# A change to a kernel

A Trainium2 kernel in raw Bass. Each change is traced through the code before it is run; then its result is given, and at the end why.

## The inputs

From the reference program:

~~~python
D_MODEL = 2048
BATCH = 1
SEQ = 256
DEPTH = 1
N_BRANCH = 4
BRANCH_WIDTH = D_MODEL // 4
LRU_WIDTH = BRANCH_WIDTH
LRU_BLOCKS = 8
LRU_BLOCK_DIM = LRU_WIDTH // LRU_BLOCKS
LRU_CONV = 4
LRU_C = 8.0
POOL_WIDTH = BRANCH_WIDTH
POOL_WINDOWS = (2, 4, 8, 16)
POOL_GROUPS = 4
POOL_GROUP_DIM = POOL_WIDTH // POOL_GROUPS
SCONV_WIDTH = BRANCH_WIDTH
SCONV_K = 3
ATTN_HEADS = 8
HEAD_DIM = BRANCH_WIDTH // ATTN_HEADS
ATTN_WIDTH = ATTN_HEADS * HEAD_DIM
Q_BLOCK = 128
D_FF = 4 * D_MODEL
EPS = 1e-6
IN_SIZES = (LRU_WIDTH, POOL_WIDTH, 3 * SCONV_WIDTH, 3 * ATTN_WIDTH, ATTN_HEADS, N_BRANCH * D_MODEL)
N_IN = sum(IN_SIZES)
MIX_WIDTH = D_MODEL // 2
N_BRANCHES = 3
CHUNK = 128
GM_WIDTH = MIX_WIDTH
GM_GROUP_CH = 128
GM_GROUPS = GM_WIDTH // GM_GROUP_CH
S5_WIDTH = MIX_WIDTH
S5_GROUP_CH = 16
S5_GROUPS = S5_WIDTH // S5_GROUP_CH
S5_STATE = 64
DT_MIN = 1e-3
DT_MAX = 1e-1
SB_WIDTH = MIX_WIDTH
SB_HEAD_DIM = 128
SB_HEADS = SB_WIDTH // SB_HEAD_DIM
SB_BLOCK = 128
def setup_inputs(seed=0):
    out = dict(first_inputs(seed))
    for name, value in second_inputs(seed + 1).items():
        if name != "x":
            out[name + "_2"] = value
    return out
def setup_inputs(seed=0):
    import zlib
    import numpy as np
    out = dict(_drawn_inputs(seed))
    spreads = {}
    factors = {'lru_br': 32.478,
     'lru_bi': 22.932,
     'q_norm_g': 4.41,
     'k_norm_g': 4.533,
     'norm1_g_2': 2.731,
     'b_gate_2': 4.159,
     'gm_norm_g_2': 8.0,
     'gm_b_s_2': 3.024,
     's5_lambda_re_2': 64.0,
     's5_lambda_im_2': 64.0,
     's5_log_dt_2': 64.0,
     's5_b_re_2': 64.0,
     's5_b_im_2': 64.0,
     's5_c_re_2': 64.0,
     's5_c_im_2': 64.0,
     's5_b_glu_2': 64.0,
     'norm2_g_2': 5.715}
    for name, (base, spread) in spreads.items():
        noise = np.random.default_rng([zlib.crc32(name.encode()), seed]).standard_normal(out[name].shape)
        drawn = base * np.exp(spread * noise) if base else spread * noise
        out[name] = __import__('jax').numpy.asarray(drawn.astype(out[name].dtype))
    for name, factor in factors.items():
        out[name] = (out[name] * factor).astype(out[name].dtype)
    return out
~~~

## The kernel

This version passes the check below. Parts that the changes do not touch are left out, as marked.

~~~python
import concourse.bass as bass
from concourse import mybir
from contextlib import ExitStack
F32 = mybir.dt.float32
F32R = mybir.dt.float32r
ACT = mybir.ActivationFunctionType
ALU = mybir.AluOpType
AX = mybir.AxisListType.X
P = 128
T = 256
NT = T // P
D = 2048
KD = D // P
CH = 512
UK = 2
NCH = D // CH
FF = 8192
NF = FF // CH
RING = 4
EPS = 1e-6
SL = 1024
NEG = -1.0e30
MODE = "both"
class Steps:
    def __init__(self, gen):
        self.gen = gen
        self.at = next(gen, None)
    def upto(self, p):
        while self.at is not None and self.at <= p:
            self.at = next(self.gen, None)
def build(nc, A, out):
    with ExitStack() as ctx:
# ... lines 33 to 35 left out
        def S(name):
            if name not in sems:
                sems[name] = ctx.enter_context(nc.semaphore(name))
            return sems[name]
# ... lines 40 to 45 left out
        with nc.sbuf_tensor("Z", [P, 2 * NY * T], F32) as Z:
# ... lines 47 to 50 left out
        G = sb("G", [P, 4 * SL])
        NA = 14
        W = sb("W", [P, NA * SL])
# ... lines 54 to 62 left out
        wf = sb("wf", [P, KD, 8])
        wfh = sb("wfh", [P, KD, 8], F32R)
        wfl = sb("wfl", [P, KD, 8], F32R)
        banks = ctx.enter_context(nc.psum_tensor("banks", [P, 8, CH], F32))
        PA = [[banks[:, 2 * b + t, :] for t in range(NT)] for b in range(2)]
        PU = [banks[:, 4 + t, :] for t in range(NT)]
        PT = [banks[:, 6 + t, :] for t in range(NT)]
# ... lines 70 to 77 left out
        s5_d, b_glu, gm_b, even = vA[:, 48:56], vA[:, 56:64], vA[:, 64:72], vA[:, 96:97]
# ... lines 79 to 83 left out
        odd = vec(1)
        nbr = vec(8)
        def slot(t, i, n=1):
            return t[:, SL * i:SL * (i + n)]
# ... lines 88 to 91 left out
        X = tok(slot(W, 0, 4), D)
        XN = tok(slot(W, 4, 4), D)
        GB = slot(W, 8, 2)
# ... lines 95 to 104 left out
        w_in, w_in2 = rows("w_in"), rows("w_in_2")
# ... lines 106 to 111 left out
        FCOL, GATE1, GATE2 = 4096, 4104, 6144
# ... lines 113 to 129 left out
        blocks = {"both": (1, 2), "first": (1,), "second": (2,)}[MODE]
        u0, ts0, down0, find = {}, {}, {}, {}
# ... lines 132 to 150 left out
        evict = {"act": S("acc_read_by_act"), "dve": S("acc_read_by_dve")}
        raw_in = [S(f"raw_in{i}") for i in range(RING)]
        hi_done, lo_done, used = S("whi_ready"), S("wlo_ready"), S("units_multiplied")
        ts_ready, ts_split = S("transposed"), S("transposes_split")
# ... lines 155 to 182 left out
        CT = [slot(Z, 8 + r).rearrange("p (i c) -> p i c", i=8) for r in range(2)]
        GW = slot(G, 3).rearrange("p (g c) -> p g c", g=8)
        BPAD = [slot(W, 4 + r) for r in range(2)]
        CPAD = [slot(W, 9 + r) for r in range(2)]
        BSRC = slot(Z, 10).rearrange("p (r j h) -> p r j h", r=2, j=32)
        CSRC = slot(Z, 4).rearrange("p (r i q) -> p r i q", r=2, i=8)
        GWSRC = slot(Z, 6).rearrange("p (g s) -> p g s", g=8)
        PLO = slot(Z, 11)[:, 0:256].rearrange("p (r k j) -> p r k j", r=2, k=4)
        PHI = slot(W, 13)[:, 768:1024].rearrange("p (r k j) -> p r k j", r=2, k=4)
        D_S, D_C, D_N = (slot(Z, 5)[:, 288 * i:288 * i + 288] for i in range(3))
# ... lines 193 to 205 stand in the diff
        MT_SRC = [(m, i) for m in (CPAD[0], CPAD[1], BPAD[0], BPAD[1], slot(Z, 6)) for i in range(2)]
        MT_DST = [slot(m, j)[:, CH * i:CH * i + CH] for m, j in ((Z, 8), (Z, 9), (Z, 2), (Z, 3), (G, 3)) for i in range(2)]
# ... lines 208 to 217 left out
        def bias_buf(n, k):
            if n == 0:
                return slot(W, 7, 2)[:, CH * k:CH * k + CH]
            return slot(W, 12)[:, CH * ((3 * n + k) % 2):CH * ((3 * n + k) % 2) + CH]
        def end_of(b, ch):
            return ch.u0 + ch.nu - u0[b, "a"]
# ... lines 224 to 230 stand in the diff
            def load(base, i, view):
                if not (isinstance(base, int) and base + i < RING):
# ... lines 233 to 243 stand in the diff
                    load(0, u0[b, "m"] + i, up[:, UK * i:UK * i + UK, 0:CH])
                with sp_.Fori(0, NF - 1) as j:
# ... lines 246 to 253 left out
            for t in range(NT):
                sp_.wait_ge(S("normed"), NT * 2 * NB + t + 1)
                sp_.dma_start(out[0, P * t:P * t + P, :], XN[:, t, :]).then_inc(S("out_written"), 16)
            sp_.wait_ge(S("out_written"), 16 * NT)
        @block.gpsimd
        def _(pool):
            count = [0]
            def chain(ins):
                count[0] += 1
                ins.then_inc(S("pool_chain"), 1)
                pool.wait_ge(S("pool_chain"), count[0])
            tt = nc.gpsimd.tensor_tensor
            gains = [A["norm_mix_g"][0], A["norm_mlp_g"][0], A["norm1_g_2"][0], A["norm2_g_2"][0]]
# ... lines 267 to 274 stand in the diff
            chain(nc.gpsimd.memset(va[96:128, :].rearrange("p (a b c) -> p a b c", b=2, c=16)[:, :, 0, :], 1.0))
            at = 0
# ... lines 277 to 284 left out
            pool.dma_start(vb[0:32, :], A["s5_lambda_re_2"][0].rearrange("(j g) p -> j (g p)", g=2)).then_inc(S("vectors_in"), 16)
            pool.dma_start(vb[32:64, :], A["s5_lambda_im_2"][0].rearrange("(j g) p -> j (g p)", g=2)).then_inc(S("vectors_in"), 16)
            pool.dma_start(ld[64:96, :], A["s5_log_dt_2"][0].rearrange("(j g) -> j g", g=2)).then_inc(S("vectors_in"), 16)
            for m, v in ((ident, 0.0), (UP, 1.0), (NLOW, -1.0), (CM, 0.0), (SM, 0.0), (S01, 1.0)):
                chain(nc.gpsimd.memset(m[:, :], v))
            for m, op, fill, base, step, cm in (
                    (ident, ALU.not_equal, 1.0, 0, -1, 1), (UP, ALU.is_ge, 0.0, 0, 1, -1),
                    (NLOW, ALU.is_ge, 0.0, 0, -1, 1), (CM, ALU.is_ge, NEG, 0, -1, 1),
                    (SM, ALU.is_gt, NEG, 0, 1, -1), (S01, ALU.is_gt, 0.0, 0, 1, -1)):
                chain(nc.gpsimd.affine_select(out=m[:, :], in_=m[:, :], compare_op=op, fill=fill, base=base,
# ... lines 295 to 301 stand in the diff
                bd = BD
                chain(nc.gpsimd.memset(slot(G, 0), 0.0))
                for w, name in enumerate(("lru_wr", "lru_wi")):
                    for half in range(2):
                        pool.dma_start(bd[64 * half:64 * half + 64, w, :, 64 * half:64 * half + 64],
                                       A[name][0].rearrange("(f a) i j -> a i f j", a=2)[half]).then_inc(S("small1_in"), 16)
                pool.dma_start(slot(G, 1)[:, 0:512].rearrange("p (g j) -> p g j", g=4),
                               A["pool_w"][0].rearrange("g i j -> i g j")).then_inc(S("small1_in"), 16)
# ... lines 310 to 315 left out
            def block2():
                pool.wait_ge(S("vA_ready"), 1)
                pool.wait_ge(used, u0[2, "a"])
                bsrc = BSRC
                for r, name in enumerate(("s5_b_re_2", "s5_b_im_2")):
                    pool.dma_start(bsrc[:, r], A[name][0].rearrange("(j g) p h -> (g p) j h", g=2)).then_inc(S("small2_in"), 16)
                csrc = CSRC
                for r, name in enumerate(("s5_c_re_2", "s5_c_im_2")):
                    pool.dma_start(csrc[:, r], A[name][0].rearrange("(i g) h q -> (g h) i q", i=8)).then_inc(S("small2_in"), 16)
                gw = GWSRC
                pool.dma_start(gw, A["gm_w_s_2"][0].rearrange("g t s -> t g s")).then_inc(S("small2_in"), 16)
# ... lines 327 to 389 stand in the diff
            def load_biases(lo, hi):
                for i in range(lo, hi):
                    if i >= 5:
                        g = find[(2, "gate", (i - 2) // 3, (i - 2) % 3)]
                        pool.wait_ge(evict["dve"], g.evicted)
                    load_bias(i // 3, i % 3)
            added = 0
            for bi_, b in enumerate(blocks):
# ... lines 398 to 402 left out
                pool.dma_start(X, XS[bi_ if NB > 1 else 0].rearrange("(t p) n -> p t n", p=P)).then_inc(S("x_in"), 16)
                for n in range(NCH):
                    order = [0, 1, 2, 3] if b == 1 else [2, 0, 1]
                    m = M[:, :, CH * n:CH * n + CH]
                    for k in order[1:]:
                        added += 1
                        pool.wait_ge(evict["dve"], find[(b, "prod", n, k)].evicted)
                        tt(m, m, TMP[added % 2], ALU.add).then_inc(S("tmp_added"), 1)
                        pool.wait_ge(S("tmp_added"), added)
                    if b == 2 and n + 1 < NCH:
                        load_biases(3 * n + 5, min(3 * n + 8, 12))
                pool.wait_ge(ts_split, ts0[b] + 16)
                load_gain(2 * bi_ + 1)
# ... lines 416 to 421 stand in the diff
        @block.scalar
        def _(act):
            st = {"hi": 0, "ts": 0, "norm": 0, "n": 0}
            def chain(ins):
                st["n"] += 1
                ins.then_inc(S("act_chain"), 1)
                act.wait_ge(S("act_chain"), st["n"])
# ... lines 429 to 439 left out
            def norm_scale(need):
                m = st["norm"]
                st["norm"] += 1
                act.wait_ge(*need)
                for t in range(NT):
                    a(XN[:, t, :], X[:, t, :], ACT.Square, accum_out=ss[:, t:t + 1]).then_inc(S("squares"), 1)
                act.wait_ge(S("mean_square"), m + 1)
                a(rs, rs, ACT.Sqrt).then_inc(S("root"), 1)
            def staged(ch, dst, f=ACT.Copy, **kw):
                act.wait_ge(used, ch.u0 + ch.nu)
                for t in range(NT):
                    ins = a(dst[:, t, :], PA[ch.n % 2][t], f, **kw)
                ins.then_inc(evict["act"], 1)
# ... lines 453 to 498 left out
            def copies(b):
                for n, (tag, t, q) in enumerate(TP[b]):
# ... lines 501 to 504 left out
                    scale = 128.0 ** -0.5 if tag[0] == "q" and b == 2 else 1.0
                    a(TDST[b][tag][:, :, P * t:P * t + P], TBANK[b].rearrange("p (f t) -> p f t", t=P),
# ... lines 507 to 513 stand in the diff
                chain(a(LE, LZ, ACT.Abs))
                a(LE, LE, ACT.Exp, scale=-1.0).then_inc(S("z_exp"), 1)
# ... lines 516 to 533 left out
            def pool_sconv():
                for h in range(2):
                    yield PMQ[h] + 2
                    act.wait_ge(S("pool_mm"), h + 1)
                    for g in range(2):
                        ins = a(P_P[:, 2 * h + g, :], PU[1][:, T * g:T * g + T], scale=pscale[:, 2 * h + g:2 * h + g + 1])
                    ins.then_inc(S("pool_scaled"), 1)
                act.wait_ge(S("pool_scaled"), 2)
                a(YH[:, 4:8, :], P_P).then_inc(S("y_hi11"), 1)
                yield 83
                act.wait_ge(S("sconv_ready"), 1)
                a(YH[:, 8:12, :], S_Y).then_inc(S("y_hi12"), 1)
            def attn1():
# ... lines 547 to 551 left out
                for h in range(8):
# ... lines 553 to 562 left out
                    if h >= 2:
                        act.wait_ge(S("attn_mm"), h - 1)
                    a(PTB[h % 2], PT[0][:, 0:3 * P]).then_inc(S("pT_ready"), 1)
                    if h % 2:
                        yield q0 + 8
# ... lines 568 to 585 stand in the diff
                    a(MT_DST[n], PT[1]).then_inc(S("s5_mT_copied"), 1)
                yield S5Q + 74
                act.wait_ge(S("s5_y"), 8)
                a(GS, GS, ACT.Gelu_apprx_tanh).then_inc(S("s5_g"), 1)
                act.wait_ge(S("s5_g"), 1)
                a(YH[:, 8:16, :], GS).then_inc(S("s5_g_hi"), 1)
            def attn2():
                for h in range(8):
                    q0 = HQ2 + 6 * h
                    yield q0 + 2
                    act.wait_ge(S("z_mm"), h + 1)
                    if h:
                        act.wait_ge(S("tri_mm"), h)
                    chain(a(A_E, PT[0][:, 0:384], ACT.Abs))
                    chain(a(A_E, A_E, ACT.Exp, scale=-1.0))
                    a(A_E, A_E, ACT.Ln, bias=1.0).then_inc(S("ln_ready"), 1)
                    yield q0 + 5
                    act.wait_ge(S("tri_mm"), h + 1)
                    if h:
                        act.wait_ge(S("sb_mm"), h)
                    a(A_W, PT[0][:, 0:384], ACT.Exp).then_inc(S("sb_w"), 1)
                    yield q0 + 8
                    act.wait_ge(S("sb_mm"), h + 1)
                    a(YH[:, 16 + h, :], PT[1][:, T:2 * T]).then_inc(S("y_hi22"), 1)
            def gmlp():
                yield GQ - 5
                act.wait_ge(S("s5_bu_read"), 32)
                act.wait_ge(evict["act"], find[(2, "gv", 1)].evicted)
                for t in range(NT):
                    a(banks[:, 4:6, :], GV[:, t, :].rearrange("p (a c) -> p a c", a=2), ACT.Square,
                      accum_out=ss[:, t:t + 1]).then_inc(S("gm_squares"), 1)
                    act.wait_ge(S("gm_squares"), t + 1)
                yield GQ - 2
                act.wait_ge(S("gm_ms"), 1)
                a(rs, rs, ACT.Sqrt).then_inc(S("gm_root"), 1)
                for n in range(4):
                    yield GQ + 10 + 2 * n
                    act.wait_ge(S("gm_T"), n + 1)
                    if n == 0:
                        act.wait_ge(S("sb_mm"), 8)
                    a(YH[:, 2 * n:2 * n + 2, :], PU[n % 2].rearrange("p (k t) -> p k t", t=T)).then_inc(S("y_hi20"), 1)
            def glu_out():
                for i in range(4):
                    yield n_a[2] + GLUQ[i] + 2
                    act.wait_ge(S("glu_T"), i + 1)
                    for kk in range(2):
                        f = 2 * i + kk
                        ins = a(SG[:, f, :], PT[i % 2][:, T * kk:T * kk + T], ACT.Sigmoid, bias=b_glu[:, f:f + 1])
                    ins.then_inc(S("glu_sig"), 1)
                yield n_a[2] + 17
                act.wait_ge(S("glu_y"), 1)
# ... lines 637 to 643 stand in the diff
                a(dst, PT[q % 2].rearrange("p (k t) -> p k t", t=T)).then_inc(S("ts_hi"), 1)
            def mlp(b):
                H0 = ts0[b] + 24
                def split_pair(j, r):
                    act.wait_ge(ts_ready, j * 2 + (H0 + r + 1))
                    a(YH[:, UK * r:UK * r + UK, :], PT[r].rearrange("p (k t) -> p k t", t=T)).then_inc(S("ts_hi"), 1)
# ... lines 650 to 684 left out
                split_pair(NF - 1, 0)
                split_pair(NF - 1, 1)
# ... lines 687 to 699 stand in the diff
                        g.upto(p_)
                for g in gens:
                    g.upto(10 ** 6)
                hi_upto(u0[b, "m"] + RING)
# ... lines 704 to 709 left out
        def _(dve):
            st = {"lo": 0, "norm": 0, "n": 0, "added": 0}
            tt, ts, stt = nc.vector.tensor_tensor, nc.vector.tensor_scalar, nc.vector.scalar_tensor_tensor
            def chain(ins):
                st["n"] += 1
                ins.then_inc(S("dve_chain"), 1)
                dve.wait_ge(S("dve_chain"), st["n"])
            def lo(base, i):
# ... lines 718 to 724 left out
            def split_lo(q, r, hi_, dst):
                dve.wait_ge(S("ts_hi"), q + 1)
                tt(dst, PT[r].rearrange("p (k t) -> p k t", t=T), hi_.bitcast(F32), ALU.subtract).then_inc(ts_split, 1)
            def norm():
                m = st["norm"]
                st["norm"] += 1
                dve.wait_ge(S("squares"), NT * (m + 1))
# ... lines 732 to 738 stand in the diff
                order = [0, 1, 2, 3] if b == 1 else [2, 0, 1]
                for ch in plan[b, "a"] + plan[b, "b"]:
# ... lines 741 to 743 left out
                    if ch.tag[0] == "gate":
                        yield end_of(b, ch) + 3
                        n, k = ch.tag[1:]
                        dve.wait_ge(used, ch.u0 + ch.nu)
                        dve.wait_ge(S(f"bias_in{k}"), 16 * (n + 1))
                        if n == 0:
                            dve.wait_ge(S("s5_state_ready"), 32)
                        for t in range(NT):
                            ins = tt(GT[k][:, t, :], acc[t], bias_buf(n, k), ALU.add)
                    elif ch.tag[0] == "prod":
                        yield end_of(b, ch) + 2
                        n, k = ch.tag[1:]
                        dve.wait_ge(used, ch.u0 + ch.nu)
                        if b == 1 and n > 0:
                            dve.wait_ge(evict["act"], find[(1, "gate", n, k)].evicted)
# ... lines 759 to 768 left out
                            ins = tt(dst[:, t, :], acc[t], GT[k][:, t, :], ALU.mult)
                    else:
# ... lines 771 to 784 stand in the diff
                tt(YL[:, kt:kt + n, :], src, YH[:, kt:kt + n, :].bitcast(F32), ALU.subtract).then_inc(yready(b, k), 1)
            def lru():
                yield 6
# ... lines 788 to 793 stand in the diff
                   fb.unsqueeze(1).to_broadcast([P, 2, 8]), ALU.add)
                ts(nbr, vA[:, 20:28], -1.0, None, ALU.mult)
# ... lines 796 to 807 left out
                ts(LS[:, 16:20], LS[:, 16:20], 8.0, None, ALU.mult).then_inc(S("log_f"), 1)
# ... lines 809 to 867 left out
            def sconv():
                yield 66
                dve.wait_ge(S("stage_copied"), 12)
                chain(tt(S_C, S_C, S_Y, ALU.mult))
                for f in range(4):
                    yield 67 + f
                    x, y = S_C[:, f, :], S_Y[:, f, :]
                    chain(ts(y, x, sconv_w[:, 8 + f:9 + f], None, ALU.mult))
                    for k in (1, 0):
                        s = 2 - k
                        chain(stt(y[:, s:T], x[:, 0:T - s], sconv_w[:, 4 * k + f:4 * k + f + 1], y[:, s:T], ALU.mult, ALU.add))
                yield 75
                dve.wait_ge(S("stage_copied"), 14)
                tt(S_Y, S_Y, S_B, ALU.mult).then_inc(S("sconv_ready"), 1)
                yield 85
                y_lo(1, 2, 8, 4, S_Y, 1)
            def attn1():
                for i, (m, f) in enumerate(((Q1, 1.0 / 8), (K1, 1.0))):
                    yield 12 + 8 * i
                    c = plan[1, "a"][i]
                    dve.wait_ge(evict["act"], c.evicted)
# ... lines 889 to 892 left out
                    ts(s16, s16, 1.0 / 64, EPS, ALU.mult, ALU.add).then_inc(S("qk_ms"), 1)
# ... lines 894 to 899 left out
                    tt(flat, flat, qg[:, i, :].unsqueeze(1).to_broadcast([P, 16, 64]), ALU.mult).then_inc(S("qk_normed"), 1)
                for h in range(8):
# ... lines 902 to 908 left out
                    ts(mx, mx, -1.0, None, ALU.mult).then_inc(S("row_max"), 1)
# ... lines 910 to 913 left out
                    ts(p_[:, 0:P], p_[:, 0:P], rsm[:, 0:1], None, ALU.mult)
                    ts(p_[:, P:3 * P], p_[:, P:3 * P], rsm[:, 1:2], None, ALU.mult).then_inc(S("p_ready"), 1)
                    if h % 2:
# ... lines 917 to 933 stand in the diff
                for k in range(8):
                    ts(D_S[:, 32 * k + 32:32 * k + 64], D_C[:, 32:64], float(1 << k), None, ALU.mult)
                chain(ts(D_S[:, 0:32], D_C[:, 32:64], 0.5, None, ALU.mult))
                magic = 1.5 * 2.0 ** 23
                chain(ts(D_N, D_S, 0.15915494309189535, magic, ALU.mult, ALU.add))
                chain(ts(D_N, D_N, magic, None, ALU.subtract))
# ... lines 940 to 949 stand in the diff
                    ins = nc.vector.tensor_copy(PHI[:, r], m[:, 160:288].rearrange("p (k j) -> p k j", k=4))
                ins.then_inc(S("powers_ready"), 1)
# ... lines 952 to 962 left out
                for dst, p, q, op in ((D_KR, D_R, D_I, ALU.add), (D_KI, D_I, D_R, ALU.subtract)):
                    tt(D_U, p, lam_re, ALU.mult)
# ... lines 965 to 970 stand in the diff
                b3 = BTMP.rearrange("p (j h) -> p j h", j=32)
                acc3 = slot(W, 6)[:, 0:512].rearrange("p (j h) -> p j h", j=32)
# ... lines 973 to 984 left out
                for j in range(32):
                    if j >= 7 and j % 4 == 3:
# ... lines 987 to 998 stand in the diff
                    tt(D1[:, 0], D1[:, 0], D2[:, 1], ALU.add)
                    chain(tt(D1[:, 1], D1[:, 1], D2[:, 0], ALU.subtract))
                    if j >= 2:
                        dve.wait_ge(S("s5_state_ready"), j - 1)
                    m = mag[:, j:j + 1].to_broadcast([P, T])
                    nc.vector.tensor_tensor_scan(ROT[j % 2][:, 0], m, D1[:, 0], 0.0, ALU.mult, ALU.add)
                    nc.vector.tensor_tensor_scan(ROT[j % 2][:, 1], m, D1[:, 1], 0.0, ALU.mult, ALU.add).then_inc(S("s5_r_ready"), 1)
                    dve.wait_ge(S("s5_r_ready"), j + 1)
                yield S5Q + 72
                skip(7)
            def skip(i):
                dve.wait_ge(S("s5_read"), 4 * i + 4)
                stt(GS[:, i, :], XI[:, i, :], s5_d[:, i:i + 1], PT[1][:, 0:T], ALU.mult, ALU.add).then_inc(S("s5_y"), 1)
            def attn2():
                for h in range(8):
                    q0 = HQ2 + 6 * h
                    yield q0 + 2
                    dve.wait_ge(S("ln_ready"), h + 1)
                    chain(stt(A_E, PT[0][:, 0:384], 0.0, A_E, ALU.max, ALU.add))
                    tt(A_E[:, 0:P], A_E[:, 0:P], S01[:, :], ALU.mult)
                    tt(A_E[:, 2 * P:3 * P], A_E[:, 2 * P:3 * P], S01[:, :], ALU.mult).then_inc(S("sp_ready"), 1)
                    yield q0 + 8
                    y_lo(2, 2, 16 + h, 1, PT[1][:, T:2 * T].unsqueeze(1), h + 1)
            def gmlp():
                yield S5Q + 75
                dve.wait_ge(S("s5_g_hi"), 1)
                tt(YL[:, 8:16, :], GS, YH[:, 8:16, :].bitcast(F32), ALU.subtract).then_inc(S("s5_g_split"), 1)
                yield GQ - 3
                dve.wait_ge(S("gm_squares"), 2)
                ts(rs, ss, 1.0 / 1024, EPS, ALU.mult, ALU.add).then_inc(S("gm_ms"), 1)
# ... lines 1029 to 1047 left out
            def glu_out():
                yield n_a[2] + 16
                dve.wait_ge(S("glu_sig"), 4)
                tt(GS, GS, SG, ALU.mult).then_inc(S("glu_y"), 1)
                yield n_a[2] + 18
                y_lo(2, 1, 8, 8, GS, 1)
# ... lines 1054 to 1116 left out
            ts(odd, even, -1.0, 1.0, ALU.mult, ALU.add).then_inc(S("vA_ready"), 1)
            dve.wait_ge(S("vA_ready"), 1)
            for b in blocks:
                lo_upto(u0[b, "a"] + RING)
                norm()
# ... lines 1122 to 1128 stand in the diff
                        g.upto(p_)
                lo_upto(u0[b, "m"] + RING - 1)
                for g in gens:
                    g.upto(10 ** 6)
# ... lines 1133 to 1139 left out
        def _(pe):
            st = {"norm": 0, "sb": 0, "s5_out": 0}
            def mm(out_, l, r, start=True, stop=True, **kw):
                return nc.tensor.matmul(out_, l, r, start=start, stop=stop, **kw)
# ... lines 1144 to 1166 left out
            def stage_transposes(b):
                stages = 0
                for n, (tag, t, q) in enumerate(TP[b]):
# ... lines 1170 to 1173 left out
                    else:
                        src = ST[stages // 2 % 2]
                        pe.wait_ge(evict["act"], find[(b, tag, 0) if b == 1 else (b,) + tag].evicted)
# ... lines 1177 to 1188 left out
            def lru():
# ... lines 1190 to 1199 left out
                pe.wait_ge(S("masks_ready"), 1)
                mm(PU[1][0:8, 0:T], LS[:, 0:8], UP[:, :])
                mm(PU[1][0:8, P:T], LS[:, 8:16], UP[:, 0:P], start=False, skip_group_check=True).then_inc(S("cum_mm"), 1)
# ... lines 1203 to 1209 stand in the diff
                    ins.then_inc(S("lru_mm"), 1)
                for h in range(2):
                    yield PMQ[h]
# ... lines 1213 to 1235 left out
            def attn1():
# ... lines 1237 to 1262 left out
            def s5():
                for n in range(10):
                    yield BQ[n]
                    src, i = MT_SRC[n]
                    if n:
                        pe.wait_ge(S("s5_mT_copied"), n)
                    pe.wait_ge(S("c_pad"), 1)
                    if n >= 4:
                        pe.wait_ge(S("b_pad"), 1)
                    if n >= 8:
                        pe.wait_ge(S("gm_w_tril"), 1)
                    for f in range(4):
                        ins = tr(PT[1][:, P * f:P * f + P], src[:, CH * i + P * f:CH * i + P * f + P])
                    ins.then_inc(S("s5_mT"), 1)
# ... lines 1277 to 1289 left out
            def s5_out():
                for j in range(32):
                    yield S5Q + 2 * j + 7
                    i, c = j // 4, 32 * (j % 4)
                    pe.wait_ge(S("s5_state_ready"), j + 1)
                    if j == 0:
                        pe.wait_ge(S("s5_mT_copied"), 10)
                    if j % 4 == 0 and i:
                        pe.wait_ge(S("s5_y"), i)
# ... lines 1299 to 1305 stand in the diff
            def attn2():
                z = PT[0]
                for h in range(8):
# ... lines 1309 to 1325 left out
                    mm(z[:, T:3 * P], ident[:, :], SM[:, :], **kw).then_inc(S("tri_mm"), 1)
                    yield q0 + 6
                    pe.wait_ge(S("sb_w"), h + 1)
                    pe.wait_ge(evict["act"], find[(2, "v", h // 4)].evicted)
# ... lines 1330 to 1338 left out
            def gmlp():
# ... lines 1340 to 1358 left out
            def glu_out():
                for i in range(4):
                    yield n_a[2] + GLUQ[i]
                    pe.wait_ge(evict["act"], find[(2, "glu", i // 2)].evicted)
                    if i >= 2:
                        pe.wait_ge(S("glu_sig"), i - 1)
                    else:
                        pe.wait_ge(yready(2, 2), 8)
                    for k in range(UK):
                        for t in range(NT):
                            ins = tr(PT[i % 2][:, T * k + P * t:T * k + P * t + P],
                                     ST[i // 2][:, t, P * (2 * (i % 2) + k):P * (2 * (i % 2) + k) + P])
# ... lines 1371 to 1376 stand in the diff
                        pe.wait_ge(S("glu_sig"), 4)
# ... lines 1378 to 1383 stand in the diff
                H1, H2 = YH, YL
                def split(j, r):
                    pe.wait_ge(ts_split, j * 2 + (H0 + r - 1))
                    pair(None, r, HB[1], 2 * P * r)
                def down(j, base, i0):
                    pe.wait_ge(ts_split, j * 2 + (H0 + 2))
                    for i in range(8):
                        n = i // 2
                        if i % 2 == 0:
                            pe.wait_ge(evict["dve"], j * 4 + (e0 + n - 1))
# ... lines 1394 to 1409 left out
                pe.wait_ge(S(f"hidden{b}_ready"), NF)
# ... lines 1411 to 1419 left out
            for b in blocks:
# ... lines 1421 to 1426 left out
                for ch in plan[b, "a"] + plan[b, "b"]:
                    if ch.n >= 2 and chunks[ch.n - 2] is not None:
                        pe.wait_ge(evict[chunks[ch.n - 2].by], chunks[ch.n - 2].evicted)
# ... lines 1430 to 1446 left out
def kernel(**inputs):
# ... lines 1448 to 1452 left out
    arrays, aps = {}, {}
    for name in _INS:
# ... lines 1455 to 1460 stand in the diff
    r = _run(nc, [arrays], core_ids=[0])
    return r.results[0]["out_0"]
~~~

## The check

Each version is built for the chip and then run in the instruction-level simulator with its race detector on. The run must end, and the outputs must be finite and agree with the reference within bounds. A version can fail by a data race, a semaphore race, a deadlock, NaN or inf, wrong values, a read of memory that it has not written, or a refusal by the build. The simulator fills memory that was never written with NaN and refuses most reads of bytes that still belong to an earlier tile. The race detector takes semaphore waits and drains, with what follows from them, as order. Queue order serves between TensorE's matmuls and transposes, except in the row-tile case below; on another engine it does not order a compute instruction's write after an earlier compute instruction's read, whatever the distance. It also counts as data races, when nothing orders them, two engines on one PSUM bank and 32-partition quadrant, reads included; two matmuls from different row tiles of one tiling mode into one bank and quadrant; and two Pool instructions in which different Q7 cores both read or both write the same 16 partitions, the cores being counted from each operand's start partition. A wait on an engine's compute instruction covers its earlier compute instructions. Most reads of SBUF or PSUM bytes last written under another tensor's name are refused, padding included.

## Change 1, to the kernel above

~~~diff
--- before.py
+++ after.py
@@ -193,13 +193,16 @@
         D_DT, D_X, D_TH, D_R, D_I = (slot(Z, 5)[:, 864 + 32 * i:896 + 32 * i] for i in range(5))
         D_KR, D_KI, D_D, D_U, D_V = (slot(Z, 11)[:, 256 + 32 * i:288 + 32 * i] for i in range(5))
         BTMP = slot(Z, 11)[:, 512:1024]
-        TAB = [slot(G, i).rearrange("p (r j l) -> p r j l", r=2, j=2) for i in range(2)]
-        W16 = slot(G, 2).rearrange("p (r j l) -> p r j l", r=2, j=32)
+        NTAB, TG = 5, 8
+        TAB = [G[:, 512 * i:512 * i + 512].rearrange("p (r t) -> p r t", r=2) for i in range(NTAB)]
+        TNEW = [slot(G, 2 * r, 2).rearrange("p (j t) -> p j t", t=T) for r in range(2)]
         ROT = [slot(W, 7)[:, 512 * i:512 * i + 512].rearrange("p (r t) -> p r t", r=2) for i in range(2)]
         D1, D2 = (slot(W, 6)[:, 512 * i:512 * i + 512].rearrange("p (r t) -> p r t", r=2) for i in range(2))
-        ST1, ST2 = slot(W, 8)[:, 0:512], slot(W, 8)[:, 512:1024]
-        STATE = ST1.rearrange("p (r t) -> p r t", r=2)
+        STATE = [m.rearrange("p (r t) -> p r t", r=2) for m in (slot(W, 8)[:, 0:512], slot(G, 2)[:, 512:1024])]
+        STMP = slot(W, 8)[:, 512:1024].rearrange("p (r t) -> p r t", r=2)
+        PARQ = 104
         S5Q, HQ2, GQ = 26, 57, 104
+        S5_TILES = 32
         GLUQ = [8, 9, 12, 13]
         n_a = {b: u0[b, "b"] - u0[b, "a"] for b in blocks}
         BQ = [6 + 2 * n for n in range(10)]
@@ -224,7 +227,7 @@
         def merge_positions(b):
             p3 = find[(b, "prod", NCH - 1, 0 if b == 1 else 2)].u0 - u0[b, "a"]
             po = find[(b, "out", 0)].u0 - u0[b, "a"]
-            return [p3 + 1 + i for i in range(6)] + [po - 1] * 2
+            return [p3 + 1 + i for i in range(6)] + [po + 3] * 2
         block = ctx.enter_context(nc.Block())
         @block.sync
         def _(sp_):
@@ -233,11 +236,22 @@
                     sp_.wait_ge(lo_done, base + (i - RING + 1))
                 sp_.dma_start(raw[:, i % RING, :].rearrange("p (k n) -> p k n", n=CH), view)\
                    .then_inc(raw_in[i % RING], 16)
+            def tables():
+                for j in range(S5_TILES):
+                    yield S5Q + 2 * j + 1 if j >= NTAB else 6 + j
+                    if j == 0:
+                        sp_.wait_ge(S("tables_saved"), 32 * S5_TILES // TG)
+                    if j >= NTAB:
+                        sp_.wait_ge(S("s5_state_ready"), j - NTAB + 1)
+                    sp_.dma_start(TAB[j % NTAB], A["tables"][j]).then_inc(S(f"table_in{j % NTAB}"), 16)
+            sp_.dma_start(X, A["x"][0].rearrange("(t p) n -> p t n", p=P)).then_inc(S("first_x_in"), 16)
             for b in blocks:
+                branch = Steps(tables() if b == 2 else iter(()))
                 for ph in "ab":
                     for ch in plan[b, ph]:
                         for i in range(ch.nu):
                             load(0, ch.u0 + i, ch.w[:, UK * i:UK * i + UK, ch.col:ch.col + CH])
+                            branch.upto(ch.u0 + i - u0[b, "a"])
                 up = rows("w_mlp_up" if b == 1 else "w_mlp_in_2")
                 dn = rows("w_mlp_down" if b == 1 else "w_mlp_out_2")
                 for i in range(8):
@@ -267,8 +281,6 @@
             gains = ({1: gains[:2], 2: gains[2:]}[blocks[0]] if NB == 1 else gains) + [A["final_g_2"]]
             def load_gain(m):
                 pool.dma_start(GB, gains[m].partition_broadcast(P)).then_inc(S("gain_in"), 16)
-            pool.dma_start(X, A["x"][0].rearrange("(t p) n -> p t n", p=P)).then_inc(S("x_in"), 16)
-            load_gain(0)
             va, vb = slot(Z, 0)[:, 0:P], slot(Z, 0)[:, P:2 * P]
             ld = slot(Z, 0)[:, 2 * P:2 * P + 2]
             chain(nc.gpsimd.memset(va, 0.0))
@@ -295,7 +307,6 @@
                                               pattern=[[step, m.shape[1]]], channel_multiplier=cm))
             nc.gpsimd.memset(NONE[:, :], -1.0).then_inc(S("masks_ready"), 1)
             def block1():
-                pool.dma_start(wf[:, :, :], w_in[:, :, FCOL:FCOL + 8]).then_inc(S("small1_in"), 16)
                 for i, name in enumerate(("q_norm_g", "k_norm_g")):
                     pool.dma_start(qg[:, i, :], A[name][0].partition_broadcast(P)).then_inc(S("small1_in"), 16)
                 pool.dma_start(fb, A["forget_b"][0].partition_broadcast(P)).then_inc(S("small1_in"), 16)
@@ -327,63 +338,46 @@
                 pool.wait_ge(S("small2_in"), 16 * 5)
                 nc.gpsimd.affine_select(out=gw, in_=gw, compare_op=ALU.is_ge, fill=0.0, base=0,
                                         pattern=[[0, 8], [-1, P]], channel_multiplier=1).then_inc(S("gm_w_tril"), 1)
-                pw, plo, w16 = PHI, PLO, W16
-                pool.wait_ge(S("powers_ready"), 1)
-                pa, pb = ST1, ST2
-                def double(c, s, lo, nj, pc, ps, ta, tb, done=None):
-                    ta = ta[:, 0:nj * lo].rearrange("p (j l) -> p j l", j=nj)
-                    tb = tb[:, 0:nj * lo].rearrange("p (j l) -> p j l", j=nj)
-                    pc = pc.unsqueeze(2).to_broadcast([P, nj, lo])
-                    ps = ps.unsqueeze(2).to_broadcast([P, nj, lo])
-                    c0, s0 = c[:, :, 0:lo], s[:, :, 0:lo]
-                    tt(ta, c0, pc, ALU.mult)
-                    chain(tt(tb, s0, ps, ALU.mult))
-                    chain(tt(c[:, :, lo:2 * lo], ta, tb, ALU.subtract))
-                    tt(ta, c0, ps, ALU.mult)
-                    chain(tt(tb, s0, pc, ALU.mult))
-                    if done is None:
-                        chain(tt(s[:, :, lo:2 * lo], ta, tb, ALU.add))
-                    else:
-                        tt(s[:, :, lo:2 * lo], ta, tb, ALU.add).then_inc(S(done[0]), 1)
-                        pool.wait_ge(S(done[0]), done[1])
-                nc.gpsimd.memset(w16[:, 0, :, 0:1], 1.0)
-                chain(nc.gpsimd.memset(w16[:, 1, :, 0:1], 0.0))
-                for k in range(4):
-                    double(w16[:, 0], w16[:, 1], 1 << k, 32, plo[:, 0, k], plo[:, 1, k], pa, pb)
-                tabs, rr = TAB, ROT
-                ps_, pq = (v.rearrange("p (r t) -> p r t", r=2) for v in (pa, pb))
-                def tables(h):
-                    tab = tabs[h % 2]
-                    if h >= 2:
-                        pool.wait_ge(S("s5_r_ready"), 2 * h - 2)
-                    for r in range(2):
-                        chain(nc.gpsimd.tensor_copy(tab[:, r, :, 0:16], w16[:, r, 2 * h:2 * h + 2, :]))
-                    for k in range(4, 8):
-                        double(tab[:, 0], tab[:, 1], 1 << k, 2, pw[:, 0, k - 4, 2 * h:2 * h + 2],
-                               pw[:, 1, k - 4, 2 * h:2 * h + 2], pb[:, 0:256], pb[:, 256:512],
-                               ("table_ready", h + 1) if k == 7 else None)
-                def remod(j):
-                    tab, r = tabs[(j // 2) % 2], rr[j % 2]
-                    c = tab[:, 0, j % 2].unsqueeze(1).to_broadcast([P, 2, T])
-                    s = tab[:, 1, j % 2].unsqueeze(1).to_broadcast([P, 2, T])
+                for j in range(S5_TILES):
+                    tab, r, state = TAB[j % NTAB], ROT[j % 2], STATE[j % 2]
+                    c, s = (tab[:, i].unsqueeze(1).to_broadcast([P, 2, T]) for i in range(2))
                     pool.wait_ge(S("s5_r_ready"), j + 1)
-                    if j:
-                        pool.wait_ge(S("s5_read"), j)
-                    tt(ps_, r, c, ALU.mult)
-                    chain(tt(pq, r, s, ALU.mult))
-                    tt(ps_[:, 0], ps_[:, 0], pq[:, 1], ALU.subtract)
-                    tt(ps_[:, 1], ps_[:, 1], pq[:, 0], ALU.add).then_inc(S("s5_state_ready"), 1)
+                    if j >= 2:
+                        pool.wait_ge(S("s5_read"), j - 1)
+                    tt(state, r, c, ALU.mult)
+                    chain(tt(STMP, r, s, ALU.mult))
+                    tt(state[:, 0], state[:, 0], STMP[:, 1], ALU.subtract)
+                    tt(state[:, 1], state[:, 1], STMP[:, 0], ALU.add).then_inc(S("s5_state_ready"), 1)
                     pool.wait_ge(S("s5_state_ready"), j + 1)
-                tables(0)
-                for h in range(16):
-                    if h + 1 < 16:
-                        tables(h + 1)
-                    remod(2 * h)
-                    remod(2 * h + 1)
                 pool.wait_ge(S("s5_read"), 32)
                 pool.dma_start(GMG, A["gm_norm_g_2"][0].partition_broadcast(P)).then_inc(S("gm_gain_in"), 16)
                 for k in range(3):
                     load_bias(0, k)
+            def make_tables():
+                ta, tb = slot(W, 10), slot(W, 11)
+                pool.wait_ge(S("powers_ready"), 1)
+                for g in range(S5_TILES // TG):
+                    c, s = TNEW
+                    if g:
+                        pool.wait_ge(S("tables_saved"), 32 * g)
+                    nc.gpsimd.memset(c[:, :, 0:1], 1.0)
+                    chain(nc.gpsimd.memset(s[:, :, 0:1], 0.0))
+                    for k in range(8):
+                        n, pw = 1 << k, (PLO if k < 4 else PHI)[:, :, k % 4, TG * g:TG * g + TG]
+                        a_ = ta[:, 0:TG * n].rearrange("p (j l) -> p j l", j=TG)
+                        b_ = tb[:, 0:TG * n].rearrange("p (j l) -> p j l", j=TG)
+                        pc, ps = (pw[:, i].unsqueeze(2).to_broadcast([P, TG, n]) for i in range(2))
+                        c0, s0 = c[:, :, 0:n], s[:, :, 0:n]
+                        tt(a_, c0, pc, ALU.mult)
+                        chain(tt(b_, s0, ps, ALU.mult))
+                        chain(tt(c[:, :, n:2 * n], a_, b_, ALU.subtract))
+                        tt(a_, c0, ps, ALU.mult)
+                        chain(tt(b_, s0, pc, ALU.mult))
+                        chain(tt(s[:, :, n:2 * n], a_, b_, ALU.add))
+                    for i, m in enumerate(TNEW):
+                        pool.dma_start(A["tables"][TG * g:TG * g + TG, :, i, :].rearrange("j p t -> p j t"), m)\
+                            .then_inc(S("tables_saved"), 16)
+                pool.wait_ge(S("tables_saved"), 32 * S5_TILES // TG)
             def load_bias(n, k):
                 pool.dma_start(bias_buf(n, k), A["b_gate_2"][0, k, CH * n:CH * n + CH].partition_broadcast(P))\
                     .then_inc(S(f"bias_in{k}"), 16)
@@ -416,6 +410,7 @@
                 pool.wait_ge(S("normed"), NT * (2 * bi_ + 2))
                 load_gain(2 * bi_ + 2)
                 if b != blocks[-1]:
+                    make_tables()
                     pool.wait_ge(evict["dve"], down0[b] + NF * NCH)
                     pool.dma_start(A["x1"].rearrange("(t p) n -> p t n", p=P), X).then_inc(S("x_saved"), 16)
                     pool.wait_ge(S("x_saved"), 16)
@@ -507,7 +502,7 @@
                       scale=scale).then_inc(S("stage_copied"), 1)
             def lru():
                 yield 1
-                act.wait_ge(S("small1_in"), 16 * 9)
+                act.wait_ge(S("wf_in"), 16)
                 a(wfh[:, :, :], wf[:, :, :]).then_inc(S("wf_hi"), 1)
                 yield 9
                 act.wait_ge(S("z_ready"), 1)
@@ -568,18 +563,20 @@
                         act.wait_ge(S("attn_mm"), h + 1)
                         i = h // 2
                         a(YH[:, 12 + i, :], PT[1][:, T * (i % 2):T * (i % 2) + T]).then_inc(S("y_hi13"), 1)
-            def s5a():
-                yield 2
+            def s5_params():
+                yield PARQ
+                act.wait_ge(S("attn_mm"), 8)
                 a(D_DT, log_dt, ACT.Exp).then_inc(S("s5_dt"), 1)
                 act.wait_ge(S("s5_x"), 1)
                 a(D_TH, D_X, ACT.Tanh, scale=0.5)
                 a(mag, D_X, ACT.Exp).then_inc(S("s5_mag"), 1)
-                yield 3
+                yield PARQ + 2
                 act.wait_ge(S("s5_reduced"), 1)
                 a(D_C, D_S, ACT.Abs).then_inc(S("s5_abs"), 1)
                 act.wait_ge(S("s5_cos_arg"), 1)
                 a(D_C, D_C, ACT.Sin)
                 a(D_S, D_S, ACT.Sin).then_inc(S("s5_sin"), 1)
+            def s5a():
                 for n in range(10):
                     yield BQ[n] + 2
                     act.wait_ge(S("s5_mT"), n + 1)
@@ -637,7 +634,7 @@
                 a(YH[:, 8:16, :], GS).then_inc(S("y_hi21"), 1)
             def merge_hi(b):
                 for i, q in enumerate(merge_positions(b)):
-                    yield q + (2 if i < 6 else 3)
+                    yield q + (2 if i < 6 else 1)
                     split_hi(ts0[b] + 8 + i, XH[:, UK * i:UK * i + UK, :])
             def split_hi(q, dst):
                 act.wait_ge(ts_ready, q + 1)
@@ -687,13 +684,15 @@
                 for i in range(4, 8):
                     hi(base, i)
                 st["hi"] = base + 8
+            act.dma_start(GB, A["norm_mix_g"][0].partition_broadcast(P)).then_inc(S("first_gain_in"), 16)
+            act.dma_start(wf[:, :, :], w_in[:, :, FCOL:FCOL + 8]).then_inc(S("wf_in"), 16)
             for bi_, b in enumerate(blocks):
                 hi_upto(u0[b, "a"] + RING)
-                norm_scale((S("x_in"), 16) if bi_ == 0 else (evict["dve"], down0[blocks[0]] + NF * NCH))
+                norm_scale((S("first_x_in"), 16) if bi_ == 0 else (evict["dve"], down0[blocks[0]] + NF * NCH))
                 for i in range(8):
                     split_hi(ts0[b] + i, XH[:, UK * i:UK * i + UK, :])
                 gens = [Steps(g) for g in ([evictions(b), copies(b)] + (
-                    [attn1(), lru(), pool_sconv()] if b == 1 else [s5a(), attn2(), gmlp(), glu_out()]) + [merge_hi(b)])]
+                    [attn1(), lru(), pool_sconv(), s5_params()] if b == 1 else [s5a(), attn2(), gmlp(), glu_out()]) + [merge_hi(b)])]
                 for p_ in range(u0[b, "m"] - u0[b, "a"]):
                     hi_upto(u0[b, "a"] + p_ + 1)
                     for g in gens:
@@ -732,7 +731,7 @@
                 ts(rs, ss, 1.0 / D, EPS, ALU.mult, ALU.add).then_inc(S("mean_square"), 1)
                 dve.wait_ge(S("root"), m + 1)
                 chain(nc.vector.reciprocal(rs, rs))
-                dve.wait_ge(S("gain_in"), 16 * (m + 1))
+                dve.wait_ge(S("gain_in") if m else S("first_gain_in"), 16 * max(m, 1))
                 for t in range(NT):
                     stt(XN[:, t, :], X[:, t, :], rs[:, t:t + 1], GB, ALU.mult, ALU.mult).then_inc(S("normed"), 1)
             def evictions(b):
@@ -771,14 +770,14 @@
                         yield end_of(b, ch) + 3
                         n = ch.tag[1]
                         dve.wait_ge(used, ch.u0 + ch.nu)
-                        dve.wait_ge(S("x_in"), 16 * (blocks.index(b) + 2))
+                        dve.wait_ge(S("x_in"), 16 * (blocks.index(b) + 1))
                         for t in range(NT):
                             x = X[:, t, CH * n:CH * n + CH]
                             ins = tt(x, acc[t], x, ALU.add)
                     ins.then_inc(evict["dve"], 1)
             def merge_lo(b):
                 for i, q in enumerate(merge_positions(b)):
-                    yield q + (2 if i < 6 else 3)
+                    yield q + (2 if i < 6 else 1)
                     split_lo(ts0[b] + 8 + i, i % 2, XH[:, UK * i:UK * i + UK, :], XL[:, UK * i:UK * i + UK, :])
             def y_lo(b, k, kt, n, src, hi_count):
                 dve.wait_ge(S(f"y_hi{b}{k}"), hi_count)
@@ -788,6 +787,7 @@
                 dve.wait_ge(S("wf_hi"), 1)
                 tt(wfl[:, :, :], wf[:, :, :], wfh[:, :, :].bitcast(F32), ALU.subtract).then_inc(S("wf_split"), 1)
                 yield 9
+                dve.wait_ge(S("small1_in"), 16 * 8)
                 dve.wait_ge(S("f_mm"), 1)
                 dve.wait_ge(S("vA_ready"), 1)
                 tt(LZ[:, 0:16].rearrange("p (t h) -> p t h", t=2), PU[1][:, 0:16].rearrange("p (t h) -> p t h", t=2),
@@ -917,17 +917,8 @@
                         yield q0 + 8
                         i = h // 2
                         y_lo(1, 3, 12 + i, 1, PT[1][:, T * (i % 2):T * (i % 2) + T].unsqueeze(1), i + 1)
-            def s5():
-                dve.wait_ge(S("vA_ready"), 1)
-                yield 1
-                dve.wait_ge(S("small2_in"), 16 * 5)
-                for r in range(2):
-                    sgn = 1.0 if r == 0 else -1.0
-                    for q in range(2):
-                        v = CPAD[r].rearrange("p (i q e) -> p i q e", i=8, q=2)[:, :, q, :]
-                        ins = ts(v, CSRC[:, r], (even, odd)[q], sgn, ALU.mult, ALU.mult)
-                ins.then_inc(S("c_pad"), 1)
-                yield 2
+            def s5_params():
+                yield PARQ
                 dve.wait_ge(S("s5_dt"), 1)
                 tt(D_X, lam_re, D_DT, ALU.mult).then_inc(S("s5_x"), 1)
                 chain(tt(D_C[:, 32:64], lam_im, D_DT, ALU.mult))
@@ -940,10 +931,10 @@
                 for c in (6.28125, 1.934051513671875e-3, 1.2556658656e-06):
                     chain(stt(D_S, D_N, -c, D_S, ALU.mult, ALU.add))
                 ts(D_S, D_S, 3.1415925, -3.1415925, ALU.min, ALU.max).then_inc(S("s5_reduced"), 1)
-                yield 3
+                yield PARQ + 2
                 dve.wait_ge(S("s5_abs"), 1)
                 ts(D_C, D_C, -1.0, 1.5707963705062866, ALU.mult, ALU.add).then_inc(S("s5_cos_arg"), 1)
-                yield 4
+                yield PARQ + 4
                 dve.wait_ge(S("s5_sin"), 1)
                 for r, m in enumerate((D_C, D_S)):
                     nc.vector.tensor_copy(PLO[:, r], m[:, 32:160].rearrange("p (k j) -> p k j", k=4))
@@ -965,6 +956,15 @@
                     chain(tt(D_V, q, lam_im, ALU.mult))
                     chain(tt(D_U, D_U, D_V, op))
                     chain(tt(dst, D_U, D_D, ALU.mult))
+            def s5():
+                yield 1
+                dve.wait_ge(S("small2_in"), 16 * 5)
+                for r in range(2):
+                    sgn = 1.0 if r == 0 else -1.0
+                    for q in range(2):
+                        v = CPAD[r].rearrange("p (i q e) -> p i q e", i=8, q=2)[:, :, q, :]
+                        ins = ts(v, CSRC[:, r], (even, odd)[q], sgn, ALU.mult, ALU.mult)
+                ins.then_inc(S("c_pad"), 1)
                 yield 5
                 def mul(dst, kk, r):
                     return tt(dst, BSRC[:, r], kk.unsqueeze(2).to_broadcast([P, 32, 16]), ALU.mult)
@@ -987,12 +987,10 @@
                         yield S5Q + 2 * j + 1
                         skip(j // 4 - 1)
                     yield S5Q + 2 * j + 2
-                    tab = TAB[(j // 2) % 2]
-                    c = tab[:, 0, j % 2].unsqueeze(1).to_broadcast([P, 2, T])
-                    s = tab[:, 1, j % 2].unsqueeze(1).to_broadcast([P, 2, T])
+                    c, s = (TAB[j % NTAB][:, i].unsqueeze(1).to_broadcast([P, 2, T]) for i in range(2))
                     bu = PU[j % 2].rearrange("p (r t) -> p r t", r=2)
                     dve.wait_ge(S("bu_mm"), j + 1)
-                    dve.wait_ge(S("table_ready"), j // 2 + 1)
+                    dve.wait_ge(S(f"table_in{j % NTAB}"), 16 * (j // NTAB + 1))
                     tt(D1, bu, c, ALU.mult)
                     tt(D2, bu, s, ALU.mult).then_inc(S("s5_bu_read"), 1)
                     dve.wait_ge(S("s5_bu_read"), j + 1)
@@ -1122,7 +1120,7 @@
                 for i in range(8):
                     split_lo(ts0[b] + i, i % 2, XH[:, UK * i:UK * i + UK, :], XL[:, UK * i:UK * i + UK, :])
                 gens = [Steps(g) for g in ([evictions(b)] + (
-                    [attn1(), lru(), pool(), sconv()] if b == 1 else [s5(), attn2(), gmlp(), glu_out()]) + [merge_lo(b)])]
+                    [attn1(), lru(), pool(), sconv(), s5_params()] if b == 1 else [s5(), attn2(), gmlp(), glu_out()]) + [merge_lo(b)])]
                 for p_ in range(u0[b, "m"] - u0[b, "a"]):
                     lo_upto(u0[b, "a"] + p_ + 1)
                     for g in gens:
@@ -1203,7 +1201,7 @@
                 for f in range(4):
                     yield LRUQ[f]
                     pe.wait_ge(S("lru_u"), 1)
-                    pe.wait_ge(S("small1_in"), 16 * 9)
+                    pe.wait_ge(S("small1_in"), 16 * 8)
                     pe.wait_ge(S("stage_copied"), sum(q < LRUQ[f] for _, _, q in TP[1]))
                     for w in range(2):
                         ins = mm(PU[1][:, T * w:T * w + T], BD[:, w, f, :], L_U[:, f, :])
@@ -1299,7 +1297,7 @@
                     if st["sb"]:
                         pe.wait_ge(yready(2, 2), st["sb"])
                     for r in range(2):
-                        ins = mm(PT[1][c:c + 32, 0:T], CT[r][:, i, c:c + 32], STATE[:, r, :], start=r == 0, stop=r == 1,
+                        ins = mm(PT[1][c:c + 32, 0:T], CT[r][:, i, c:c + 32], STATE[j % 2][:, r, :], start=r == 0, stop=r == 1,
                                  tile_position=(0, c))
                     ins.then_inc(S("s5_read"), 1)
                     st["s5_out"] = j + 1
@@ -1371,6 +1369,9 @@
                     ins.then_inc(S("glu_T"), 1)
             def merge(b, before):
                 for i, q in enumerate(merge_positions(b)):
+                    if i == 6:
+                        yield q - 4
+                        pe.wait_ge(ts_split, ts0[b] + 14)
                     yield q
                     pe.wait_ge(S("tmp_added"), before + (gates_of(b) - 1) * (i // 2 + 1))
                     if i == 0 and b == 2:
@@ -1378,6 +1379,7 @@
                     g = ts0[b] + 8 + i
                     pe.wait_ge(ts_split, g - 1)
                     pair(g, i % 2, M, 2 * P * i)
+                yield q + 2
                 pe.wait_ge(ts_split, ts0[b] + 16)
             def mlp(b):
                 H0, e0 = ts0[b] + 24, down0[b]
@@ -1455,6 +1457,7 @@
         a = _np.ascontiguousarray(inputs[name])
         arrays[f"in_{name}"] = a
         aps[name] = nc.dram_tensor(f"in_{name}", a.shape, _mybir.dt.from_np(a.dtype), kind="ExternalInput").ap()
+    aps["tables"] = nc.dram_tensor("tables", (32, 128, 2, T), _mybir.dt.float32, kind="Internal").ap()
     aps["x1"] = nc.dram_tensor("x1", (T, D), _mybir.dt.float32, kind="Internal").ap()
     out = nc.dram_tensor("out_0", (1, T, D), _mybir.dt.float32, kind="ExternalOutput").ap()
     build(nc, aps, out)
~~~

### Trace

1. Hunks in order.
- Buffers: `TAB` becomes five 512-word slices of G (words 0..2559). `TNEW` covers G 0..4095. `STATE` becomes two buffers, W8[0:512] and G2[512:1024]; `STMP` is W8[512:1024].
- `merge_positions`: the last pair moves from `po - 1` to `po + 3`.
- sync: first X load on `first_x_in`; new `tables()` with `tables_saved`, `s5_state_ready`, `table_in0..4`.
- Pool: loses the X, gain 0 and wf loads; `block2` loses table building; `make_tables` is new, using W10, W11, G and DRAM `tables`.
- ACT: `wf_in`, `first_gain_in`, and `s5_params` in block 1; merge offsets change from 3 to 1.
- DVE: `gain_in` and `x_in` counts, a `small1_in` wait, `s5_params` moved to block 1, table waits.
- PE: `small1_in` 16*8, `STATE[j % 2]`, two extra yields in `merge`.
- `kernel`: Internal tensor `tables`.

2. Buffer arithmetic. TAB[4] ends at word 2560, where STATE[1] begins; STATE[1] ends at 3072, where GW (G3) begins. TNEW halves are 2048 = 8*256 words each. The five table buffers and the second state do not overlap. No SBUF is added.

3. Gain and X counts. Gain 0 uses its own semaphore. At m=1 the wait is `16 * max(1, 1)` = 16, met by `load_gain(1)`; m=2 needs 32, met by `load_gain(2)`. The Pool X load for block 1 brings `x_in` to 16, and `blocks.index(b) + 1` asks for 16; block 2 asks for 32. Could gain 1 overwrite GB during the first norm? Pool first waits `ts_split` at ts0+16, beyond the norm. The guard in front of the X reload is in left-out lines.

4. wf and small1. Printed small1 DMAs are two gains, forget_b, four BD pieces and pool_w: 8, agreeing with 16*8. Formerly `wf_hi` implied all nine. Who still needs that? DVE reads `fb` after its new wait at position 9. DVE attn1 reads `qg` at 12 or later, past it. PE waits 16*8 before BD, and the pool matmuls come later in the same PE generator. ACT waits `wf_in` 16 before reading wf. Each moved read has its own cover.

5. `s5_params` at 104. ACT 104: waits `attn_mm` 8, Exp, increments `s5_dt`, waits `s5_x`. DVE 104: waits `s5_dt`, increments `s5_x`, goes on to `s5_reduced`. ACT 106 waits `s5_reduced`, increments `s5_abs`, waits `s5_cos_arg`; DVE 106 gives it; DVE 108 waits `s5_sin`. No cycle appears: weight splitting through unit 104 precedes these calls on both engines, and the ring only needs earlier PE units. `log_dt` is ordered because DVE passes `vA_ready` before any attention work.

6. Do those bytes survive? PLO and D_KR/D_KI lie in Z11, D_S in Z5, PHI in W13[768:1024]. Printed block 1 outputs use tiles 4..15 of YH/YL, and MLP splits use YH tiles 0..3. If YH/YL overlay Z, slots 5 and 11 are tiles 20..23, untouched by these. Definitions of block 1's TMP, GT and M are left out, so W13 cannot be checked fully.

7. `make_tables`. For g=0, memsets then chain; k=0 writes column 1 from column 0, k=7 writes 128..255 from 0..127. Scratch is 8*128 = 1024 words, exactly one slot. Each a_/b_ pair is followed by a chained instruction, and the sum is chained before reuse. The power slice is [P,2,8]; PLO holds doublings 0..3, PHI 4..7, so multiplying by angle·2^k is right. g=1 waits 32, g=3 waits 96, the end waits 128. Every issued DMA is covered, so the shared semaphore never has an ambiguous partial count. The DMA source partitions are dim 0; the j step is on the DRAM side. `powers_ready` comes from block 1's DVE code, before `normed`, so Pool is not stuck.

8. G, W10 and W11 reuse. `make_tables` runs after `normed` of the second norm, which follows the out evictions and thus PE's completed branch units. Readers of BD and gate data are finished by then. The MLP's own hidden buffers are partly left out, but nothing printed places them in G or W10/W11.

9. Table loads. j=0..4 issue at 6..10 after `tables_saved` 128: DRAM read-after-write is ordered by completion. j=5 issues at 37 after `s5_state_ready` 1. Pool's state 0 waited `s5_r_ready` 1, which covers DVE's reads of TAB[0], and its own last increment covers its reads. j=31 waits 27, that is state 26, the previous user of TAB[1]. DVE waits `table_in1` 16*7 at j=31; indices 1,6,...,31 give seven loads.

10. Can sync starve the ring? At j the queue stops at position 2j+27 for state j-5, produced around DVE position 2j+18. Its preceding state read is PE position 2j+19 (state j-7). Units up to 2j+27 are already loaded. DVE needs table j at 2j+28, and reaching that load needs `lo_done` only to 2j+24. The margins hold.

11. State double buffer. Pool j waits `s5_read` j-1, so state j-2 was read. For j=2 it waits 1; for j=31, 30. STMP is protected by the wait on `s5_state_ready` j+1. ROT[j%2] is rewritten only after `s5_state_ready` j-1. PE uses the same parity.

12. Gates of block 2 wait only `s5_state_ready` 32, but STATE[1] now sits in G and PE still reads state 31. Could a gate buffer in G overwrite it? PE reads state 31 at 26+62+7 = 95; a gate also waits `used` of its own units. The phase sizes are left out, but GQ work extends to 120 and the glu work is tied to n_a, suggesting gates later than 95. PE order then covers the read.

13. Merge. In block 1 the last products take 8 units, so po = p3+8. At po-1 PE waits split 14, met by ACT/DVE at po (i=5, p3+8); their ring work for that position needs only about `used` po-3. XH tiles 0..11 are therefore ready for out units po..po+5. Pairs 6 and 7 transpose at po+3, split at po+4, and PE waits 16 at po+5, before units po+6 and po+7 read tiles 12..15. `tmp_added` for n=3 is still awaited. In block 2 po = p3+12, looser. PT is distinct from PA, so the open accumulation is undisturbed.

14. Block 2 removals. `c_pad` keeps its `small2_in` wait. ACT writes GW in G3 only after PE's wait on `gm_w_tril`, behind Pool's final `tables_saved` wait. No printed wait on `table_ready` remains.

15. Weighing. No printed line yields a fault. The riskiest new access is the reload of TAB over a table being read, closed by `sp_.wait_ge(S("s5_state_ready"), j - NTAB + 1)`. The residual risk is the unseen block 1 placement around W13 and Z5/Z11. The forecast is a pass.

Verdict before the run: it passes the check (chance of passing: 77 in 100).

### Result

The version passed the check.

## Why change 1 passed

A near version deadlocked:

~~~text
DeadlockException: Deadlock detected!
simulate(): machine quiescent with 45 timeline(s) still parked — deadlock:
  core 0 I-1615: parked on SemWait { wait: SyncWait { sync_type: semaphore, id: 101, ant_name: Some("acc_read_by_dve"), wait_mode: sem_ge_imm, wait_value: Some(4), wait_reg: None }, receive_overhead_ns: 35 }
  core 0 I-268: parked on SemWait { wait: SyncWait { sync_type: semaphore, id: 107, ant_name: Some("wlo_ready"), wait_mode: sem_ge_imm, wait_value: Some(106), wait_reg: None }, receive_overhead_ns: 0 }
[cut]
~~~

From that version to this one:

~~~diff
--- before.py
+++ after.py
@@ -1121,5 +1121,5 @@
                     split_lo(ts0[b] + i, i % 2, XH[:, UK * i:UK * i + UK, :], XL[:, UK * i:UK * i + UK, :])
                 gens = [Steps(g) for g in ([evictions(b)] + (
-                    [attn1(), lru(), pool(), sconv()] if b == 1 else [s5(), attn2(), gmlp(), glu_out()]) + [merge_lo(b)])]
+                    [attn1(), lru(), pool(), sconv(), s5_params()] if b == 1 else [s5(), attn2(), gmlp(), glu_out()]) + [merge_lo(b)])]
                 for p_ in range(u0[b, "m"] - u0[b, "a"]):
                     lo_upto(u0[b, "a"] + p_ + 1)
~~~

`s5_params` is a handshake between two queues. ACT sends `s5_dt`, then runs `act.wait_ge(S("s5_x"), 1)`. Only the DVE generator sends `s5_x`, with `tt(D_X, lam_re, D_DT, ALU.mult).then_inc(S("s5_x"), 1)`. It runs only if it is in DVE's list: `[attn1(), lru(), pool(), sconv(), s5_params()]`. With it there, both start at `PARQ` = 104, and the exchanges `s5_dt`, `s5_x`, `s5_reduced`, `s5_abs`, `s5_cos_arg`, `s5_sin` alternate without a cycle.

The near version leaves only that entry out. ACT then stops at position 104, just after `hi_upto(u0[b, "a"] + p_ + 1)` with argument 105 if block 1 starts at unit 0. The next high split never comes, so DVE cannot make the matching low split. The parked wait on `wlo_ready` for 106 fits this. The wait on `acc_read_by_dve` for 4 is likely a further consequence; the message names neither the engine nor the wait on `s5_x`, which its visible part does not show. `powers_ready` would be missing too.

The rule comes from the code: a generator that is defined but not listed emits nothing, so its increments do not exist. The message confirms the deadlock.

The trace in hindsight. Step 5 decided it: it pairs the ACT and DVE halves from 104 to 108 in an order without a cycle. It took for granted that the DVE generator is registered and did not quote the list entry, the one line the near version lacks.

One statement is false: step 12 says that block 2's gates wait only on `s5_state_ready` 32. For n = 0 they also wait `dve.wait_ge(S(f"bias_in{k}"), 16 * (n + 1))`, and Pool issues `load_bias(0, k)` only after `pool.wait_ge(S("s5_read"), 32)`. Printed semaphores therefore order PE's read of state 31 before any gate write, and no guess about gate positions is needed. Recounts agree: 8 `small1_in` loads, seven loads of `TAB[1]`, state 31 read at 95, queue stop at 2j+27.

Steps 6, 8 and 13 rested partly on left-out lines: the Z overlay, W10/W11/W13 users, and unit counts in the plan. The pass settles these doubts for the checker only; a chip run is not run.

To carry over. When a change moves a cross-engine handshake into a new generator, check on each engine that the generator is in the list that is stepped in that block, and that every wait's increment is emitted there.
